# A change to a kernel

A Trainium2 kernel in raw Bass. Each change is traced through the code before it is run; then its result is given, and at the end why.

## The inputs

From the reference program:

~~~python
D_MODEL = 1024
BATCH = 1
SEQ = 256
DEPTH = 1
SSM_GROUP = 16
SSM_STATE = 64
SSM_WIDTH = D_MODEL // 2
SSM_GROUPS = SSM_WIDTH // SSM_GROUP
HEAD_DIM = 64
N_HEADS = D_MODEL // HEAD_DIM
N_KV = N_HEADS // 4
HPG = N_HEADS // N_KV
ATTN_WIDTH = N_HEADS * HEAD_DIM
KV_WIDTH = N_KV * HEAD_DIM
CMP_BLOCK = 32
CMP_STRIDE = 16
CMP_HIDDEN = 4 * HEAD_DIM
SLC_BLOCK = 64
SLC_TOPK = 16
WINDOW = 512
Q_CHUNK = 64
FORCED_SCORE = 1e4
IN_WIDTH = ATTN_WIDTH + 6 * KV_WIDTH + 3 * N_HEADS + SSM_WIDTH + 2 * D_MODEL
N_GROUPS = 4
EXP_PER_GROUP = 8
N_EXPERTS = N_GROUPS * EXP_PER_GROUP
TOPK_IN_GROUP = 2
D_EXPERT = D_MODEL // 4
MOE_BLOCK = 128
EPS = 1e-6
NEG = -1e30
GRID_W = 64
CTX_LEN = 256
NA_HEADS = 8
NA_WIN_R = 8
NA_WIN_C = 16
GQA_HEADS = 8
GQA_KV_HEADS = 2
Q_BLOCK = 128
ROPE_THETA = 10000.0
N_EXPERTS_2 = 32
TOP_K = 4
D_FF = D_MODEL
SWIGLU_LIMIT = 7.0
SWIGLU_ALPHA = 1.702
EXPERT_BLOCK = 128
NORM_EPS = 1e-6
NA_WIDTH = NA_HEADS * HEAD_DIM
IN_COLS = sum(IN_SPLITS)
def setup_inputs(seed=0):
    out = dict(first_inputs(seed))
    for name, value in second_inputs(seed + 1).items():
        if name != "x":
            out[name + "_2"] = value
    return out
def setup_inputs(seed=0):
    import zlib
    import numpy as np
    out = dict(_drawn_inputs(seed))
    spreads = {}
    factors = {'ada_b': 2.86,
     'norm1_g': 8.0,
     'ssm_lam_re': 8.0,
     'ssm_lam_im': 3.211,
     'ssm_log_dt': 3.302,
     'ssm_b_re': 4.525,
     'ssm_b_im': 6.224,
     'ssm_c_re': 5.281,
     'ssm_c_im': 4.282,
     'nsa_cmp_pos': 8.0,
     'norm2_g': 2.701,
     'moe_b_group': 8.0,
     'moe_b_expert': 7.041,
     'g_pre_mix_2': 2.766,
     'g_post_ffn_2': 4.008,
     'rpb_2': 4.691,
     'g_qnorm_2': 4.212,
     'g_knorm_2': 6.384,
     'b_router_2': 3.074,
     'b_gu_2': 8.0,
     'b_dn_2': 8.0}
    for name, (base, spread) in spreads.items():
        noise = np.random.default_rng([zlib.crc32(name.encode()), seed]).standard_normal(out[name].shape)
        drawn = base * np.exp(spread * noise) if base else spread * noise
        out[name] = __import__('jax').numpy.asarray(drawn.astype(out[name].dtype))
    for name, factor in factors.items():
        out[name] = (out[name] * factor).astype(out[name].dtype)
    return out
~~~

## The kernel

This version passes the check below. Parts that the changes do not touch are left out, as marked.

~~~python
from contextlib import ExitStack
import numpy as np
import concourse.bass as bass
from concourse import mybir
F32 = mybir.dt.float32
BF16 = mybir.dt.bfloat16
I32 = mybir.dt.int32
ALU = mybir.AluOpType
ACT = mybir.ActivationFunctionType
AX = mybir.AxisListType
P = 128
T = 256
# ... lines 13 to 19 left out
E = 32
GROUP = {1: 4, 2: 1}
SLOTS = {1: 32, 2: 64}
MORE = 32
MAXB = {n: 1 + (T - SLOTS[n]) // MORE for n in (1, 2)}
# ... lines 25 to 110 left out
class Counts:
    def __init__(self, known):
        self.known, self.names, self.values, self.n = known, {}, {}, {}
    def mark(self, sem, key):
        name = self.names[id(sem)]
# ... lines 116 to 118 left out
    def nth(self, sem, key):
        return 1 if self.known is None else self.known[self.names[id(sem)], key]
def program(nc, A, const, ssm, tables, out, known):
    counts = Counts(known)
    mark, nth = counts.mark, counts.nth
    with ExitStack() as ctx:
        def sb(name, shape, dt=F32):
            return ctx.enter_context(nc.sbuf_tensor(name, shape, dt))
        def sem(name):
            return ctx.enter_context(nc.semaphore(name))
        def signal(name):
            s = sem(name)
# ... lines 131 to 133 left out
        def cst(name, a=None, b=None):
            at, n = CONST[name]
            return K[:, at + (a or 0):at + (n if b is None else b)]
# ... lines 137 to 149 left out
        tab = sb("tables", [P, NTABLES])
# ... lines 151 to 159 left out
        ps = ctx.enter_context(nc.psum_tensor("ps", [P, 8, 512], F32))
# ... lines 161 to 212 left out
        blocks = [[hT[:, 4 * kv + c // 4, T + (c % 4) * 64:T + (c % 4 + 1) * 64] for c in range(16)] for kv in range(2)]
# ... lines 214 to 245 left out
        M = Lay()
        biasB = M(3072)
        bias16 = biasB[:, 0:1536].bitcast(BF16)
        bias32 = carve(4608, 3072)
        xsP, xsM = M(KD, P), M(KD, MORE)
        ohgF, ohgM = M(TT, P), M(TT, P)
        ohsF, ohsM = M(TT, P), M(TT, P)
        ohtF, ohtM = [M(T), M(T)], M(T)
        ysF, ysM = M(512), M(512)
        xsM1 = biasB[:, 0:1024].rearrange("p (k s) -> p k s", s=P)
        ysF1, ysM1 = biasB[:, 1024:2048], biasB[:, 2048:3072]
        glu = M(512)
# ... lines 258 to 263 stand in the diff
        lg = M(TT, 36)
        le = M(TT, E)
        Am = M(TT, E)
        Wt = M(TT, E + 4)
        sel = M(TT, E + 8)
        t1 = M(E * E)
        t2 = M(E * E)
        gx = M(TT, 8)
        m8 = M(TT, 8)
        rt = M(TT, 16)
        crow = M(4, E)
        tabI = sb("tabI", [1, 2, E], I32)
# ... lines 276 to 305 left out
        chunk(("glu", 0), wcols("ssm_w_glu", 0, 512, 512), 4, 512)
# ... lines 307 to 332 left out
        full = [sem(f"ring_full{s}") for s in range(RING)]
        freed = sem("ring_freed")
# ... lines 335 to 341 left out
        def load(sp, key, i, src, shape):
            if i >= RING:
                sp.wait_ge(freed, i - RING + 1)
            sp.dma_start(slot_ap(i, shape), src).then_inc(full[i % RING], 16)
        const_in = sem("constants_in")
        tables_in = sem("tables_in")
        ssm_loaded = sem("ssm_loaded")
        ctx_in = sem("ctx_in")
        bias_in = [sem("bias_in0"), sem("bias_in1")]
        biasb_in = sem("expert_biases_in")
        xin = sem("x_in")
        filled = signal("psum_filled")
        emptied = signal("psum_emptied")
        vemptied = signal("psum_emptied_by_vector")
        madeV = signal("made_by_vector")
        madeA = signal("made_by_scalar")
        blocks_made = sem("blocks_made")
        rows_made = sem("residual_rows_made")
        out_sem = sem("out_stored")
        STEPS = ("gather_onehot", "gathered", "xs", "spread_onehot", "spreadT", "spread", "hidden", "glu", "sig",
# ... lines 362 to 375 stand in the diff
                    first(it, u, g)
        block = ctx.enter_context(nc.Block())
        pending = [0]
        def mm(*a, start, stop, **k):
            ins = nc.tensor.matmul(*a, start=start, stop=stop, **k)
            if pending[0] and start and not stop:
                ins.then_inc(freed, pending[0])
# ... lines 383 to 385 left out
        def _(sp):
            sp.dma_start(K[:, :], const[:, :]).then_inc(const_in, 16)
            for i in range(n1):
                key, src, shape = chunks[i]
                load(sp, key, i, src, shape)
                if key == ("u", 0):
                    sp.dma_start(arena[:, 1024:2560], ssm).then_inc(ssm_loaded, 16)
                if i == RING - 1:
                    sp.dma_start(tab[:, :], tables).then_inc(tables_in, 16)
            def load_moe1(group, wait):
                for j in range(3 * GROUP[1]):
                    wait(j)
                    src = A["moe_w_" + ("gate", "up", "down")[j // 4]][bass.ds(group * 4 + j % 4, 1)].rearrange("e p c -> p (e c)")
# ... lines 399 to 415 stand in the diff
            def load_moe2(e, wait):
                for j in range(12):
                    i = moe2_at + j
                    wait(i, j)
                    if j < 8:
                        src = A["w_gu_2"][bass.ds(e, 1), j * P:(j + 1) * P, :].rearrange("e p c -> p (e c)")
                        sp.dma_start(ring[:, i % RING, :], src).then_inc(full[i % RING], 16)
                    else:
                        src = A["w_dn_2"][bass.ds(e, 1), (j - 8) * 256:(j - 7) * 256, :].rearrange("e (k p) c -> p (e k) c", p=P)
                        sp.dma_start(slot_ap(i, (2, D)), src).then_inc(full[i % RING], 16)
            def free2(e, j):
                if j == 7:
                    sp.wait_ge(s2["hidden"], e)
                elif j == 11:
                    sp.wait_ge(s2["down"], e)
                else:
                    sp.wait_ge(used2, 10 * e - 10 + (j + 1 if j < 7 else j))
            load_moe2(0, lambda i, j: sp.wait_ge(freed, n1 + i - RING - front2_at + 1))
            with sp.Fori(1, E) as e:
                load_moe2(e, lambda i, j: free2(e, j))
            for tt in range(TT):
                for h in range(2):
                    sp.wait_ge(madeV, nth(madeV, ("out", tt, h)))
                    sp.dma_start(out[tt * P:(tt + 1) * P, h * 512:(h + 1) * 512], scaled[:, tt, h, :]).then_inc(out_sem, 16)
            sp.wait_ge(out_sem, 16 * TT * 2)
        @block.gpsimd
        def _(g):
            g.wait_ge(madeA, nth(madeA, "cols"))
            for kv in range(2):
                g.wait_ge(emptied, nth(emptied, ("p1", 6 + kv)))
                for c in range(16):
                    b = blocks[kv][c]
# ... lines 448 to 455 left out
            for tt in range(TT):
                if tt == 1:
                    g.wait_ge(filled, nth(filled, ("S", 2, 3)))
                for h in range(8):
                    for r in range(2):
                        row = 2 * tt + r
                        src = bass.AP(tensor=A["rpb_2"].tensor, offset=h * 465 + (7 - row) * 31 + 15 - 63,
# ... lines 463 to 475 left out
        def _(pe):
# ... lines 477 to 480 left out
            def transpose(dst, src):
                return nc.tensor.transpose(dst, src, ident[0:src.shape[0], 0:src.shape[0]])
# ... lines 483 to 651 left out
            def scores(n, i, u):
# ... lines 653 to 684 left out
                last.then_inc(filled, mark(filled, ("S", n, i)))
            def turned(n, i, u):
# ... lines 687 to 757 left out
            def gate_products(n):
                for i in range(gate_at[0], gate_at[0] + n):
                    group, m, k = i // (2 * KD), i // KD % 2, i % KD
                    if i % (2 * KD) == 0:
                        gate_at[1] = weights(pe, gate_keys[group])
                        if group % 8 == 0:
                            pe.wait_ge(madeV, nth(madeV, ("constant", 1 + group // 8)))
                        else:
                            pe.wait_ge(emptied, nth(emptied, ("gate", group - 1)))
                    last = mm(ps[:, 7, m * T:(m + 1) * T], gate_at[1][:, k, m * P:(m + 1) * P], hT[:, k, 0:T], start=k == 0, stop=k == KD - 1)
                    if i % (2 * KD) == 2 * KD - 1:
                        last.then_inc(filled, mark(filled, ("gate", group)))
                        freeing()
                gate_at[0] += n
            def attention(n, units):
                scores(n, 0, units[0])
                scores(n, 1, units[1])
                router_constant(n)
                turned(n, 0, units[0])
                for i, u in enumerate(units):
                    if i + 2 < len(units):
                        if n == 2 and units[i + 2] == ("na", 0, 1):
                            pe.wait_ge(madeV, nth(madeV, ("bias", 1)))
                        scores(n, i + 2, units[i + 2])
                    gate_products(128 * (i + 1) // len(units) - 128 * i // len(units))
                    if i + 1 < len(units):
                        turned(n, i + 1, units[i + 1])
# ... lines 785 to 789 left out
            w = weights(pe, ("glu", 0))
# ... lines 791 to 857 left out
            def gather_group(s, onehot):
                for k in range(KD):
                    for tt in range(TT):
                        last = mm(ps[:, 2 * (k // 4), (k % 4) * P:(k % 4 + 1) * P], hN[:, tt, k * P:(k + 1) * P], onehot[:, tt, :],
                                  start=tt == 0, stop=tt == 1)
                last.then_inc(s["gathered"], 1)
            def gather(s, xs_onehot):
# ... lines 865 to 868 left out
                last.then_inc(s["gathered"], 1)
            def gather_half(s, onehot, half, bank=0):
# ... lines 871 to 874 left out
                last.then_inc(s["gathered"], 1)
            def spread_turn(s, onehot, bank, at):
                for tt in range(TT):
                    last = transpose(ps[:, bank, at + tt * P:at + (tt + 1) * P], onehot[:, tt, :])
                last.then_inc(s["spreadT"], 1)
            def scatter_group(s, ys, onehotT):
                for k in range(KD):
                    last = mm(ps[:, 4 + k // 2, (k % 2) * T:(k % 2 + 1) * T], ys[:, k * P:(k + 1) * P], onehotT,
                              start=False, stop=False, skip_group_check=True)
                last.then_inc(s["scattered"], 1)
            def scatter(s, ys, onehotT):
                for tt in range(TT):
                    for h in range(2):
                        r = 64 * h
# ... lines 889 to 895 stand in the diff
            def group_tile(it, u, j, shape):
# ... lines 897 to 911 stand in the diff
                for half in range(2):
                    for f in range(2):
                        for x in range(4):
                            last = mm(ps[32 * x:32 * x + 32, 3 * half, :], actT[:, f, x * 32:(x + 1) * 32],
                                      w[x][:, f, half * 512:(half + 1) * 512], start=f == 0, stop=f == 1)
                last.then_inc(s["down"], 1)
            def rows2(e, j):
# ... lines 919 to 921 left out
            def hidden2(e, u, s, xs):
                for n in range(2):
                    for r in range(2):
                        mm(ps[64 * r:64 * r + 64, 1 + n, :], esel16[u][0:96], bias16[0:96, n * D + r * 512:n * D + (r + 1) * 512],
                           start=True, stop=False)
                for k in range(KD):
                    w = rows2(e, k)
                    for n in range(2):
                        for r in range(2):
                            last = mm(ps[64 * r:64 * r + 64, 1 + n, :], xs[:, k, :], w[:, n, r * 512:(r + 1) * 512],
                                      start=False, stop=k == KD - 1)
                    if k == KD - 1:
                        last.then_inc(s["hidden"], 1)
                    else:
                        last.then_inc(used2, 1)
            def down2(e, u, s):
                for r in range(2):
                    mm(ps[64 * r:64 * r + 64, 3, :], esel16[u][0:96], bias16[0:96, 2048 + r * 512:2048 + (r + 1) * 512], start=True, stop=False)
                for f in range(8):
                    w = rows2(e, 8 + f // 2)
                    for r in range(2):
                        last = mm(ps[64 * r:64 * r + 64, 3, :], actT[:, f % 4, (f // 4) * 64:(f // 4 + 1) * 64],
# ... lines 944 to 946 left out
                last.then_inc(s["down"], 1)
            def hidden_strips(e, u, s, xs):
                for n in range(2):
                    for x in range(4):
                        mm(ps[32 * x:32 * x + 32, 1 + n, 0:256], esel16[u][0:96, 0:MORE],
                           bias16[0:96, n * D + x * 256:n * D + (x + 1) * 256], start=True, stop=False)
                for k in range(KD):
                    w = rows2(e, k)
                    for n in range(2):
                        for x in range(4):
                            last = mm(ps[32 * x:32 * x + 32, 1 + n, 0:256], xs[:, k, :], w[:, n, x * 256:(x + 1) * 256],
                                      start=False, stop=k == KD - 1)
                last.then_inc(s["hidden"], 1)
            def down_strips(e, u, s):
                for h in range(2):
                    mm(ps[64 * h:64 * h + 32, 3, :], esel16[u][0:96, 0:MORE], bias16[0:96, 2048 + h * 512:2560 + h * 512], start=True, stop=False)
                for i in range(4):
                    w = [rows2(e, 8 + (4 * part + i) // 2) for part in range(2)]
                    for q in range(4):
                        h, f = q // 2, 4 * (q % 2) + i
                        last = mm(ps[32 * q:32 * q + 32, 3, :], actT[:, f % 2, (f // 2) * MORE:(f // 2 + 1) * MORE],
                                  w[q % 2][:, f % 2, h * 512:(h + 1) * 512], start=f == 4, stop=i == 3)
# ... lines 969 to 1006 stand in the diff
                run_experts(pe, 1, further, first, begin)
                pe.wait_ge(s["ys"], E // GROUP[1] + 1)
                pe.wait_ge(s["spread"], E // GROUP[1] + 1)
                scatter_group(s, ysF1, ohtF[1])
            def moe2():
                s, x = S[2, "first"], S[2, "more"]
                def further(it, u, e, q, b):
                    pe.wait_ge(s["ys"], e + 1)
                    pe.wait_ge(x["gather_onehot"], q + 1)
                    gather(x, ohgM[:, :, 0:MORE])
# ... lines 1017 to 1023 stand in the diff
                    down_strips(e, u, x)
                    pe.wait_ge(x["ys"], q + 1)
                    pe.wait_ge(x["spread"], q + 1)
                    scatter(x, ysM, ohtM)
                def first(it, u, e):
                    hidden2(e, u, s, xsP[:, :, u * SLOTS[2]:(u + 1) * SLOTS[2]])
                    if u == 0:
                        pe.wait_ge(s["gather_onehot"], it + 2)
                        gather_half(s, ohgF, 0)
                    pe.wait_ge(s["ys"], e + 1)
                    scatter(s, ysF, ohtF[(u + 1) % 2])
                    if u == 1:
# ... lines 1036 to 1042 stand in the diff
                def begin(it, u, e):
                    pe.wait_ge(s["xs"], it * 2 + 2)
                    pe.wait_ge(s["spread"], e + 1)
                    pe.wait_ge(s["spread_onehot"], e + 1)
                pe.wait_ge(s["gather_onehot"], 1)
                for half in range(2):
                    gather_half(s, ohgF, half, 3 * half)
                pe.wait_ge(madeV, nth(madeV, ("tables", 2)))
                run_experts(pe, 2, further, first, begin)
                pe.wait_ge(s["ys"], E + 1)
                pe.wait_ge(s["spread"], E + 1)
                scatter(s, ysF, ohtF[1])
# ... lines 1055 to 1174 left out
        def _(act_):
            a = nc.scalar.activation
            act_.dma_start(hN[:, :, :], A["x"].rearrange("(a p) d -> p a d", p=P)).then_inc(xin, 16)
            def copy(dst, src, scale=1.0):
                return a(dst, src, ACT.Copy, scale=scale)
            def sqrt(key, dst):
                act_.wait_ge(madeV, nth(madeV, ("var", key)))
                a(dst, dst, ACT.Sqrt).then_inc(madeA, mark(madeA, ("std", key)))
# ... lines 1183 to 1193 left out
            a(csil[:, :], cols[:, 0, 104:128], ACT.Sigmoid).then_inc(madeA, mark(madeA, "cols"))
# ... lines 1195 to 1206 left out
            def mod_rows(g):
                act_.wait_ge(filled, nth(filled, ("mod rows", g)))
                copy(mod_row.rearrange("p a b -> p (a b)"), ps[:, 3, :]).then_inc(emptied, mark(emptied, ("mod rows", g)))
# ... lines 1210 to 1261 left out
            for i, (n, c, _) in enumerate(IN1):
                if n in ("u", "q"):
                    dst = (uT if n == "u" else qT)[:, 2 * c:2 * c + 2, :]
                    take(lambda b: copy(dst, two(b), 0.125 if n == "q" else 1.0))
                elif n in ("kslc", "kwin"):
                    dst = kslc if n == "kslc" else kwin
# ... lines 1268 to 1281 left out
                else:
                    take(lambda b: copy((vslc if n == "vslc" else vwin)[:, :, :], two(b)))
# ... lines 1284 to 1290 left out
            take(lambda b: a(gates[:, :, :], b[:, 0:96].rearrange("p (a b) -> p a b", a=2), ACT.Sigmoid))
# ... lines 1292 to 1298 left out
            copy(hid.rearrange("p a b -> p (a b)"), ps[:, 1, 0:256]).then_inc(madeA, mark(madeA, "hid"))
# ... lines 1300 to 1302 left out
            copy(kcT, ps[:, 0, 0:60])
            copy(vcN[0:NCMP, :, :].rearrange("p a b -> p (a b)"), ps[0:NCMP, 1, 0:256]).then_inc(madeA, mark(madeA, "kc"))
# ... lines 1305 to 1327 left out
            def turned(n, i, u):
# ... lines 1329 to 1331 left out
                if nk == 16:
                    last = copy(pt[0:NCMP, 0:4 * P], ps[0:NCMP, 4, :])
                else:
                    w = ns * nk
                    last = copy(pt[:, 0:w], ps[:, 4:6, :].rearrange("p a b -> p (a b)")[:, 0:w])
                last.then_inc(madeA, mark(madeA, ("PT", n, i)))
            def outs(n, i, u):
                if n == 1:
# ... lines 1340 to 1343 left out
                    last = copy(oT[:, 2 * g:2 * g + 2, tt * P:(tt + 1) * P], ps[:, 6, 0:2 * P].rearrange("p (a b) -> p a b", a=2))
                else:
# ... lines 1346 to 1350 left out
                    last = copy(o2[:, at:at + 4, tt * P:(tt + 1) * P], ps[:, 6, :].rearrange("p (h t) -> p h t", t=P))
                last.then_inc(emptied, mark(emptied, ("O", n, i)))
            gate_at = [0]
            def gate_products(n):
                for i in range(gate_at[0], gate_at[0] + n):
                    if i % (2 * KD) == 2 * KD - 1:
                        group = i // (2 * KD)
                        c, x = group // 2 % 4, group % 2
                        act_.wait_ge(filled, nth(filled, ("gate", group)))
                        dst = mgd[:, 2 * c:2 * c + 2, :] if x == 0 else hT[:, 2 * c:2 * c + 2, T:2 * T]
                        copy(dst, ps[:, 7, :].rearrange("p (m t) -> p m t", t=T)).then_inc(emptied, mark(emptied, ("gate", group)))
                gate_at[0] += n
            def attention(n, units):
                exp(n, 0, units[0])
                exp(n, 1, units[1])
                turned(n, 0, units[0])
                for i, u in enumerate(units):
                    if i + 2 < len(units):
                        exp(n, i + 2, units[i + 2])
                    gate_products(128 * (i + 1) // len(units) - 128 * i // len(units))
                    if i + 1 < len(units):
                        turned(n, i + 1, units[i + 1])
                    outs(n, i, u)
            def sigmoids(key):
                act_.drain()
                a(mgd[:, :, :], mgd[:, :, :], ACT.Sigmoid)
                a(hT[:, :, T:2 * T], hT[:, :, T:2 * T], ACT.Sigmoid).then_inc(madeA, mark(madeA, key))
            def moe_front(n):
# ... lines 1379 to 1387 left out
                if n == 2:
                    act_.wait_ge(filled, nth(filled, "gain row"))
                    for h in range(2):
                        last = copy(grow[:, h, :], ps[:, 5 + h, :])
# ... lines 1392 to 1398 left out
            def moe(n):
                s, x = S[n, "first"], S[n, "more"]
                gs, sh = scales[n]
                def half_out(s, half, dst, bank):
                    for k in range(4):
                        d = 4 * half + k
                        last = a(dst[:, d, :], ps[:, bank, k * P:(k + 1) * P], ACT.Identity, scale=gs[:, d:d + 1], bias=sh[:, d:d + 1])
                    last.then_inc(s["xs"], 1)
                def block_of(s, q, onehotT, second=None):
# ... lines 1408 to 1429 stand in the diff
                else:
# ... lines 1431 to 1438 stand in the diff
                last = a(sgl[:, m, :, :].rearrange("p a b -> p (a b)"), ps[:, m, :], ACT.Sigmoid)
            last.then_inc(madeA, mark(madeA, "ysig"))
            sigmoids("gates")
            moe_front(1)
            moe(1)
            act_.wait_ge(ctx_in, 16)
            for tt in range(TT):
                a(hflat[:, (2 + tt) * D:(3 + tt) * D], ctxN[:, tt, :], ACT.Square, accum_out=rn[:, tt:tt + 1])
# ... lines 1447 to 1481 left out
            for h in range(2):
                def kv_b(b):
                    copy(kbN[:, 2 * h:2 * h + 2, :], two(b)[:, :, 0:P])
                    return copy(vbN[:, 2 * h:2 * h + 2, :], two(b)[:, :, P:2 * P])
                take2(kv_b)
            for c in range(2):
                take2(lambda b: copy(qbN[:, :, c * 256:(c + 1) * 256], two(b)))
            sqrt("heads", rn[:, 0:24])
            for m in range(4):
                take2(lambda b: copy(kaT[:, m, :], b))
            for c in range(2):
                for h in range(2):
                    take2(lambda b: copy(vN[:, 2 * h:2 * h + 2, c * 256:(c + 1) * 256], two(b)))
            for c in range(2):
                take2(lambda b: copy(qaT[:, 2 * c:2 * c + 2, :], two(b), 0.125))
            act_.wait_ge(filled, nth(filled, "qbT"))
            for n in range(2):
                last = copy(qbT[:, 2 * n:2 * n + 2, :], two(ps[:, 4 + n, :]), 0.125)
            act_.wait_ge(filled, nth(filled, "kbT"))
            copy(kbT[0:64, 0, :], ps[0:64, 6, :])
            copy(kbT[64:128, 1, :], ps[64:128, 6, :])
            copy(kbT[64:128, 0, :], ps[64:128, 7, :])
            copy(kbT[0:64, 1, :], ps[0:64, 7, :]).then_inc(emptied, mark(emptied, "kbT"))
# ... lines 1505 to 1527 left out
        def _(v):
# ... lines 1529 to 1534 left out
            def rms(key, bank, dst, n=D):
                v.wait_ge(filled, nth(filled, ("ss", key)))
                ts(dst, ps[:, bank, 0:T], 1.0 / n, EPS, ALU.mult, ALU.add).then_inc(madeV, mark(madeV, ("var", key)))
                v.wait_ge(madeA, nth(madeA, ("std", key)))
                V.reciprocal(dst, dst)
                v.drain()
            def modulate(dst, src, r, gs, sh, key):
                for k in range(KD):
                    last = stt(dst[:, k, :], src[:, k, :], gs[:, k:k + 1], r, ALU.mult, ALU.mult)
                if sh is not None:
                    v.drain()
                    for k in range(KD):
                        last = ts(dst[:, k, :], dst[:, k, :], sh[:, k:k + 1], None, ALU.add)
# ... lines 1548 to 1661 left out
            def maxima(n, i, u):
                v.wait_ge(filled, nth(filled, ("S", n, i)))
# ... lines 1664 to 1666 left out
                dst = stat[:, i % 2, 0:ns].rearrange("p (a s) -> p a s", a=2)
                V.tensor_reduce(dst, sc[:, :, :, 0:m], AX.X, ALU.max, negate=True).then_inc(madeV, mark(madeV, ("mx", n, i)))
# ... lines 1669 to 1688 left out
            def attention(n, units):
                maxima(n, 0, units[0])
                maxima(n, 1, units[1])
                router_constant(n)
                normalise(n, 0, units[0])
                for i, u in enumerate(units):
                    if i + 1 < len(units):
                        normalise(n, i + 1, units[i + 1])
                    if n == 2 and i == 6:
                        bias(1)
                    if i + 2 < len(units):
                        maxima(n, i + 2, units[i + 2])
# ... lines 1701 to 1711 left out
            def clear_tables(n):
# ... lines 1713 to 1715 left out
                V.memset(ohtF[1], 0.0)
# ... lines 1717 to 1801 left out
            def block_tables(n):
                N = E if n == 2 else E // 4
                cnt = ps[0:1, 1, 384:384 + E]
                c0, c1 = crow[0:1, 0, 0:N], crow[0:1, 1, 0:N]
                if n == 1:
                    step(V.tensor_reduce(c1, cnt.rearrange("o (p x) -> o p x", x=4), AX.X, ALU.max))
                    cnt = c1
                step(ts(c0, cnt, 1.0 / MORE, (-SLOTS[n] - 0.5) / MORE + 0.5, ALU.mult, ALU.add))
# ... lines 1810 to 1815 stand in the diff
            def shares(n):
                v.wait_ge(madeA, nth(madeA, ("exp", n)))
                step(tt_(Wt[:, :, 0:E], Wt[:, :, 0:E], Am[:, :, :], ALU.mult))
                V.tensor_reduce(rt[:, :, 10], Wt[:, :, 0:E], AX.X, ALU.add)
                if n == 1:
                    step(V.tensor_reduce(rt[:, :, 11], rt[:, :, 0:4], AX.X, ALU.add))
                    step(tt_(rt[:, :, 10], rt[:, :, 10], rt[:, :, 11], ALU.mult))
# ... lines 1823 to 1826 left out
            def moe(n):
                s, x = S[n, "first"], S[n, "more"]
                def of_slots(slots):
                    return slots[:, None, None, :].broadcast_to([P, TT, 4, SLOTS[1]])
                def of_group(table, g):
                    return table[:, :, bass.ds(g * 4, 4)][:, :, :, None].broadcast_to([P, TT, 4, SLOTS[1]])
                def gather_onehot(s, dst, g, slots, pair=1):
                    if n == 1:
                        last = tt_(dst.rearrange("p a (x s) -> p a x s", s=SLOTS[1]), of_slots(slots), of_group(sel, g), ALU.is_equal)
                    else:
                        for x in range(pair):
                            for tt in range(TT):
                                m = slots.shape[1]
                                last = ts(dst[:, tt, x * m:(x + 1) * m], slots, sel[:, tt, bass.ds(g + x, 1)], None, ALU.is_equal)
                    last.then_inc(s["gather_onehot"], 1)
                def spread_onehot(s, dst, g, slots):
                    if n == 1:
                        d4 = dst.rearrange("p a (x s) -> p a x s", s=SLOTS[1])
                        step(tt_(d4, of_slots(slots), of_group(sel, g), ALU.is_equal))
                        last = tt_(d4, d4, of_group(Wt, g), ALU.mult)
                    else:
                        for tt in range(TT):
                            m = slots.shape[1]
                            for x in range(P // m):
                                e = bass.ds(g, 1)
                                last = ts(dst[:, tt, x * m:(x + 1) * m], slots, sel[:, tt, e], Wt[:, tt, e],
                                          ALU.is_equal, ALU.mult)
                    last.then_inc(s["spread_onehot"], 1)
                gs, sh = scales[n]
                def xs_out(s, dst):
                    src = ps[:, 3, 0:KD * MORE].rearrange("p (k s) -> p k s", s=MORE)
                    step(tt_(dst, src, each(gs, MORE), ALU.mult))
                    tt_(dst, dst, each(sh, MORE), ALU.add).then_inc(s["xs"], 1)
                def pair_out(s, dst, half=0, bank=0):
                    for k in range(4):
                        d = 4 * half + k
                        last = ts(dst[:, d, :], ps[:, bank, k * P:(k + 1) * P], gs[:, d:d + 1], sh[:, d:d + 1], ALU.mult, ALU.add)
                    last.then_inc(s["xs"], 1)
                def ys_out(s, dst, dst1):
                    if n == 1:
                        V.tensor_copy(dst1[:, 0:512], ps[:, 0, :])
                        V.tensor_copy(dst1[:, 512:1024], ps[:, 3, :]).then_inc(s["ys"], 1)
                    else:
                        V.tensor_copy(dst, ps[:, 3, :]).then_inc(s["ys"], 1)
                def select(dst, e):
# ... lines 1872 to 1878 stand in the diff
                        tt_(lin[:, 0:w], ps[:, 1, w:2 * w], glu[:, 0:w], ALU.mult)
                    else:
                        ts(glu[:, 0:w], ps[:, 1, 0:w], 7.0, None, ALU.min).then_inc(s["glu"], 1)
                        ts(lin[:, 0:w], ps[:, 2, 0:w], 7.0, -7.0, ALU.min, ALU.max)
                        v.drain()
# ... lines 1884 to 1890 stand in the diff
                    gather_onehot(x, ohgM, e, slots)
                    spread_onehot(x, ohsM, e, slots)
                    v.wait_ge(x["gathered"], q + 1)
                    pair_out(x, xsM1) if n == 1 else xs_out(x, xsM)
# ... lines 1895 to 1910 stand in the diff
                    v.wait_ge(s["down"], e + 1)
                    ys_out(s, ysF, ysF1)
# ... lines 1913 to 1918 stand in the diff
                shares(n)
                spread_onehot(s, ohsF, 0, slots0)
                v.wait_ge(s["gathered"], n)
                if n == 1:
                    pair_out(s, xsP, 0, 0)
# ... lines 1924 to 1930 stand in the diff
            V.reciprocal(rn[:, 4:6], rn[:, 4:6]).then_inc(madeV, mark(madeV, "ctx r"))
            v.wait_ge(filled, nth(filled, "moe1"))
            for c in range(4):
                for k in (2 * c, 2 * c + 1):
                    last = stt(xT[:, k, :], ps[:, 4 + k // 2, (k % 2) * T:(k % 2 + 1) * T], mod1[:, 40 + k:41 + k], xT[:, k, :], ALU.mult, ALU.add)
                last.then_inc(madeV, mark(madeV, ("moe1 out", c)))
            V.memset(crow[:, 3, 2:3], 0.0).then_inc(madeV, mark(madeV, ("shift", 2)))
# ... lines 1938 to 2024 left out
def kernel(**inputs):
# ... lines 2026 to 2034 left out
    tables = dict(zip(("constants_dram", "ssm_dram", "tables_dram"), packed(views)))
    arrays.update(tables)
    known = None
    for _ in range(2):
# ... lines 2039 to 2041 left out
        const, ssm, tab = [nc.dram_tensor(name, a.shape, F32, kind="ExternalInput").ap() for name, a in tables.items()]
# ... lines 2043 to 2046 left out
~~~

## The check

Each version is built for the chip and then run in the instruction-level simulator with its race detector on. The run must end, and the outputs must be finite and agree with the reference within bounds. A version can fail by a data race, a semaphore race, a deadlock, NaN or inf, wrong values, a read of memory that it has not written, or a refusal by the build. The simulator fills memory that was never written with NaN and refuses most reads of bytes that still belong to an earlier tile. The race detector takes semaphore waits and drains, with what follows from them, as order. Queue order serves between TensorE's matmuls and transposes, except in the row-tile case below; on another engine it does not order a compute instruction's write after an earlier compute instruction's read, whatever the distance. It also counts as data races, when nothing orders them, two engines on one PSUM bank and 32-partition quadrant, reads included; two matmuls from different row tiles of one tiling mode into one bank and quadrant; and two Pool instructions in which different Q7 cores both read or both write the same 16 partitions, the cores being counted from each operand's start partition. A wait on an engine's compute instruction covers its earlier compute instructions. Most reads of SBUF or PSUM bytes last written under another tensor's name are refused, padding included.

## Change 1, to the kernel above

~~~diff
--- before.py
+++ after.py
@@ -258,6 +258,7 @@
         lin = M(512)
         sg = M(512)
         act = M(512)
+        act_more = M(256)
         actT = M(4, P)
         esel16 = [M(SLOTS[2] // 2).bitcast(BF16), M(SLOTS[2] // 2).bitcast(BF16)]
         zero16 = M(256).bitcast(BF16)
@@ -362,14 +363,16 @@
                  "act", "turned", "actT", "down", "ys", "scattered")
         S = {(n, kind): {x: sem(f"moe{n}_{kind}_{x}") for x in STEPS} for n in (1, 2) for kind in ("first", "more")}
         used2 = sem("moe2_rows_used")
-        gates_used = sem("moe1_gate_weights_used")
         def run_experts(eng, n, further, first, begin=lambda *_: None):
             with eng.Fori(0, E // GROUP[n] // 2) as it:
                 for u in range(2):
                     g = it * 2 + u
+                    if n == 1:
+                        begin(it, u, g)
                     more = eng.value_load(tabI[0:1, 0, bass.ds(g, 1)], min_val=0, max_val=MAXB[n] - 1)
                     before = eng.value_load(tabI[0:1, 1, bass.ds(g, 1)], min_val=0, max_val=E * (MAXB[n] - 1))
-                    begin(it, u, g)
+                    if n == 2:
+                        begin(it, u, g)
                     with eng.If(more > 0):
                         with eng.Fori(0, more) as b:
                             further(it, u, g, before + b, b + 1)
@@ -399,17 +402,26 @@
                     i = moe1_at + j
                     sp.dma_start(ring[:, i % RING, :], src).then_inc(full[i % RING], 16)
             s1, s2 = S[1, "first"], S[2, "first"]
-            def free1(j, groups):
-                sp.wait_ge((gates_used, s1["hidden"], s1["down"])[j // 4], groups)
+            def free1(j, groups, blocks):
+                if j == 0:
+                    sp.wait_ge(s1["hidden"], groups)
+                    sp.wait_ge(S[1, "more"]["hidden"], blocks + 1)
+                elif j == 8:
+                    sp.wait_ge(s1["down"], groups)
+            def blocks_until(group):
+                return sp.value_load(tabI[0:1, 0, bass.ds(group + 8, 1)], min_val=0, max_val=E * (MAXB[1] - 1))
             load_moe1(0, lambda j: sp.wait_ge(freed, moe1_at + j - RING + 1))
+            sp.wait_ge(madeV, nth(madeV, ("tables", 1)))
             with sp.Fori(1, E // 4) as group:
-                load_moe1(group, lambda j: free1(j, group))
+                blocks = blocks_until(group - 1)
+                load_moe1(group, lambda j: free1(j, group, blocks))
+            blocks = blocks_until(E // 4 - 1)
             for i in range(n1, len(chunks)):
                 key, src, shape = chunks[i]
                 at = index[key]
                 if at - RING < front2_at:
                     groups, j = divmod(at - RING - moe1_at, 3 * GROUP[1])
-                    free1(j, groups + 1)
+                    free1(j, groups + 1, blocks)
                 else:
                     sp.wait_ge(freed, n1 + at - RING - front2_at + 1)
                 sp.dma_start(slot_ap(at, shape), src).then_inc(full[at % RING], 16)
@@ -889,7 +901,7 @@
                         last = mm(ps[:, 4 + 2 * tt + h, :], onehotT[r:r + 64, tt * P:(tt + 1) * P], ys[r:r + 64, :],
                                   start=False, stop=False, skip_group_check=True)
                 last.then_inc(s["scattered"], 1)
-            def act_turn(n, s):
+            def act_turn(n, s, act):
                 for j in range(n):
                     last = transpose(ps[:, 3, j * P:(j + 1) * P], act[:, j * P:(j + 1) * P])
                 last.then_inc(s["turned"], 1)
@@ -897,15 +909,13 @@
                 i = moe1_at + 3 * GROUP[1] * u + j
                 pe.wait_ge(full[i % RING], it * 32 + 16 * (i // RING + 1))
                 return slot_ap(i, shape)
-            def hidden_group(it, u, s, xs, first):
+            def hidden_group(it, u, s, xs):
                 for n in range(2):
                     w = [group_tile(it, u, 4 * n + x, (KD, 256)) for x in range(4)]
                     for k in range(KD):
                         for x in range(4):
                             last = mm(ps[32 * x:32 * x + 32, 1, n * 256:(n + 1) * 256], xs[:, k, x * 32:(x + 1) * 32],
                                       w[x][:, k, :], start=k == 0, stop=k == KD - 1)
-                    if n == 0 and first:
-                        last.then_inc(gates_used, 1)
                 last.then_inc(s["hidden"], 1)
             def down_group(it, u, s):
                 w = [group_tile(it, u, 8 + x, (2, D)) for x in range(4)]
@@ -969,38 +979,40 @@
                 last.then_inc(s["down"], 1)
             def moe1():
                 s, x = S[1, "first"], S[1, "more"]
+                def begin(it, u, p):
+                    pe.wait_ge(s["xs"], p * 2 + 2)
+                    hidden_group(it, u, s, xsP)
+                    pe.wait_ge(s["gather_onehot"], p + 2)
+                    pe.wait_ge(s["ys"], p + 1)
+                    gather_group(s, ohgF)
+                    pe.wait_ge(s["spread"], p + 1)
+                    pe.wait_ge(s["spread_onehot"], p + 1)
+                    spread_turn(s, ohsF, 3, T)
                 def further(it, u, p, q, b):
-                    pe.wait_ge(s["ys"], p + 1)
+                    pe.wait_ge(s["xs"], p * 2 + 4)
                     pe.wait_ge(x["gather_onehot"], q + 1)
                     gather_group(x, ohgM)
+                    pe.wait_ge(s["act"], p + 1)
                     pe.wait_ge(x["xs"], q * 2 + 2)
-                    hidden_group(it, u, x, xsM1, False)
+                    hidden_group(it, u, x, xsM1)
+                    pe.wait_ge(s["spread"], p + 2)
                     pe.wait_ge(x["spread_onehot"], q + 1)
                     spread_turn(x, ohsM, 3, T)
                     pe.wait_ge(x["act"], q + 1)
-                    act_turn(2, x)
+                    act_turn(2, x, act_more)
                     pe.wait_ge(x["actT"], q + 1)
                     pe.wait_ge(x["spread"], q + 1)
                     down_group(it, u, x)
                     pe.wait_ge(x["ys"], q + 1)
                     scatter_group(x, ysM1, ohtM)
                 def first(it, u, p):
-                    hidden_group(it, u, s, xsP, True)
-                    pe.wait_ge(s["gather_onehot"], p + 2)
-                    pe.wait_ge(s["ys"], p + 1)
-                    gather_group(s, ohgF)
-                    pe.wait_ge(s["spread_onehot"], p + 1)
-                    spread_turn(s, ohsF, 3, T)
                     pe.wait_ge(s["act"], p + 1)
-                    act_turn(2, s)
+                    act_turn(2, s, act)
                     scatter_group(s, ysF1, ohtF[(u + 1) % 2])
                     pe.wait_ge(s["actT"], p + 1)
                     pe.wait_ge(s["spread"], p + 2)
                     pe.wait_ge(s["xs"], p * 2 + 4)
                     down_group(it, u, s)
-                def begin(it, u, p):
-                    pe.wait_ge(s["xs"], p * 2 + 2)
-                    pe.wait_ge(s["spread"], p + 1)
                 pe.wait_ge(s["gather_onehot"], 1)
                 gather_group(s, ohgF)
                 pe.wait_ge(madeV, nth(madeV, ("tables", 1)))
@@ -1017,7 +1029,7 @@
                     pe.wait_ge(x["xs"], q + 1)
                     hidden_strips(e, u, x, xsM)
                     pe.wait_ge(x["act"], q + 1)
-                    act_turn(2, x)
+                    act_turn(2, x, act)
                     pe.wait_ge(x["spread_onehot"], q + 1)
                     spread_turn(x, ohsM, 1, 0)
                     pe.wait_ge(x["actT"], q + 1)
@@ -1036,7 +1048,7 @@
                         pe.wait_ge(s["xs"], it * 2 + 3)
                         gather_half(s, ohgF, 1)
                     pe.wait_ge(s["act"], e + 1)
-                    act_turn(4, s)
+                    act_turn(4, s, act)
                     spread_turn(s, ohsF, 1, 0)
                     pe.wait_ge(s["actT"], e + 1)
                     down2(e, u, s)
@@ -1408,22 +1420,37 @@
                     if second is not None:
                         act_.wait_ge(s["hidden"], q)
                         half_out(s, 0, xsP, 0)
-                    if n == 1 and s is x:
+                    if n == 1:
                         act_.wait_ge(s["gathered"], q)
                         half_out(s, 1, xsM1, 2)
                     w = 512 if n == 2 and s is not x else 256
                     act_.wait_ge(s["glu"], q)
                     a(sg[:, 0:w], glu[:, 0:w], ACT.Sigmoid, scale=1.702 if n == 2 else 1.0).then_inc(s["sig"], 1)
-                    if n == 1 and s is not x:
-                        act_.wait_ge(s["gathered"], q + 1)
-                        half_out(s, 1, xsP, 2)
-                    act_.wait_ge(s["turned"], q)
-                    copy(actT.rearrange("p a b -> p (a b)")[:, 0:w], ps[:, 3, 0:w]).then_inc(s["actT"], 1)
+                    if n == 1:
+                        spread_out(s, q, onehotT)
+                    turned_out(s, q, w)
                     if second is not None:
                         act_.wait_ge(s["gathered"], second * 2 + 4)
                         half_out(s, 1, xsP, 0)
+                    if n == 2:
+                        spread_out(s, q, onehotT)
+                def turned_out(s, q, w):
+                    act_.wait_ge(s["turned"], q)
+                    copy(actT.rearrange("p a b -> p (a b)")[:, 0:w], ps[:, 3, 0:w]).then_inc(s["actT"], 1)
+                def spread_out(s, q, onehotT):
                     act_.wait_ge(s["spreadT"], q)
                     copy(onehotT, ps[:, 3, T:2 * T] if n == 1 else ps[:, 1, 0:T]).then_inc(s["spread"], 1)
+                def begin(it, u, e):
+                    act_.wait_ge(s["glu"], e + 1)
+                    a(sg[:, 0:256], glu[:, 0:256], ACT.Sigmoid).then_inc(s["sig"], 1)
+                    act_.wait_ge(s["gathered"], e + 2)
+                    half_out(s, 1, xsP, 2)
+                    spread_out(s, e + 1, ohtF[u % 2])
+                def first(it, u, e):
+                    if n == 1:
+                        turned_out(s, e + 1, 256)
+                    else:
+                        block_of(s, e + 1, ohtF[u % 2], it if u == 1 else None)
                 if n == 2:
                     act_.wait_ge(s["gathered"], 1)
                     half_out(s, 0, xsP, 0)
@@ -1431,8 +1458,11 @@
                     act_.wait_ge(s["gathered"], 1)
                     half_out(s, 1, xsP, 2)
                 act_.wait_ge(madeV, nth(madeV, ("tables", n)))
-                run_experts(act_, n, lambda it, u, e, q, b: block_of(x, q + 1, ohtM),
-                            lambda it, u, e: block_of(s, e + 1, ohtF[u % 2], it if n == 2 and u == 1 else None))
+                further = lambda it, u, e, q, b: block_of(x, q + 1, ohtM)
+                if n == 1:
+                    run_experts(act_, 1, further, first, begin)
+                else:
+                    run_experts(act_, 2, further, first)
             attention(1, units1)
             act_.wait_ge(filled, nth(filled, "z"))
             for m in range(2):
@@ -1810,6 +1840,8 @@
                 step(ts(c0, c0, MAGIC, None, ALU.add))
                 step(ts(c0, c0, -MAGIC, 0.0, ALU.add, ALU.max))
                 step(V.tensor_tensor_scan(c1, cst("ones", 0, N)[0:1], c0, 0.0, ALU.mult, ALU.add))
+                if n == 1:
+                    V.tensor_copy(tabI[0:1, 0, 8:8 + N], c1)
                 step(tt_(c1, c1, c0, ALU.subtract))
                 V.tensor_copy(tabI[0:1, 0, 0:N], c0)
                 V.tensor_copy(tabI[0:1, 1, 0:N], c1).then_inc(madeV, mark(madeV, ("tables", n)))
@@ -1872,7 +1904,7 @@
                     V.tensor_copy(dst[0:96], cst("third")[0:96, bass.ds(e, 1)].broadcast_to([96, SLOTS[2]]))
                 def units(s, q):
                     w = 512 if n == 2 and s is not x else 256
-                    v.wait_ge(s["hidden"], q)
+                    v.wait_ge(s["hidden"], q + 1 if n == 1 and s is x else q)
                     if n == 1:
                         V.tensor_copy(glu[:, 0:w], ps[:, 1, 0:w]).then_inc(s["glu"], 1)
                         v.drain()
@@ -1884,7 +1916,8 @@
                         stt(lin[:, 0:w], lin[:, 0:w], 1.0, glu[:, 0:w], ALU.add, ALU.mult)
                     v.drain()
                     v.wait_ge(s["sig"], q)
-                    tt_(act[:, 0:w], lin[:, 0:w], sg[:, 0:w], ALU.mult).then_inc(s["act"], 1)
+                    dst = act_more if n == 1 and s is x else act
+                    tt_(dst[:, 0:w], lin[:, 0:w], sg[:, 0:w], ALU.mult).then_inc(s["act"], 1)
                 slots0 = cst("time", 1, SLOTS[n] + 1)
                 def further(it, u, e, q, b):
                     slots = cst("time", 1)[:, bass.ds(b * MORE + (SLOTS[n] - MORE), MORE)]
@@ -1895,16 +1928,19 @@
                     units(x, q + 1)
                     v.wait_ge(x["down"], q + 1)
                     ys_out(x, ysM, ysM1)
-                def first(it, u, e):
+                def begin(it, u, e):
                     units(s, e + 1)
-                    if n == 1:
-                        v.wait_ge(s["gathered"], e + 2)
-                        pair_out(s, xsP)
-                        gather_onehot(s, ohgF, e + 2, slots0)
-                    else:
-                        select(esel16[(u + 1) % 2], e + 1)
+                    v.wait_ge(s["gathered"], e + 2)
+                    pair_out(s, xsP)
+                    gather_onehot(s, ohgF, e + 2, slots0)
                     v.wait_ge(s["spreadT"], e + 1)
                     spread_onehot(s, ohsF, e + 1, slots0)
+                def first(it, u, e):
+                    if n == 2:
+                        units(s, e + 1)
+                        select(esel16[(u + 1) % 2], e + 1)
+                        v.wait_ge(s["spreadT"], e + 1)
+                        spread_onehot(s, ohsF, e + 1, slots0)
                     if n == 2 and u == 1:
                         v.wait_ge(s["gathered"], it * 2 + 4)
                         gather_onehot(s, ohgF, it * 2 + 4, slots0, 2)
@@ -1913,6 +1949,8 @@
                 gather_onehot(s, ohgF, 0, slots0, 1 if n == 1 else 2)
                 V.memset(rt[:, :, 13:14], 0.0).then_inc(s["ys"], 1)
                 V.memset(crow[:, 3, 0:1], 0.0).then_inc(s["spread"], 1)
+                if n == 1:
+                    V.memset(crow[:, 3, 1:2], 0.0).then_inc(x["hidden"], 1)
                 block_tables(n)
                 if n == 2:
                     select(esel16[0], 0)
@@ -1924,7 +1962,10 @@
                 else:
                     pair_out(s, xsP, 1, 3)
                 gather_onehot(s, ohgF, n, slots0, n)
-                run_experts(v, n, further, first)
+                if n == 1:
+                    run_experts(v, 1, further, first, begin)
+                else:
+                    run_experts(v, 2, further, first)
             moe_front(1)
             moe(1)
             v.wait_ge(madeA, nth(madeA, "ctx std"))
~~~

### Trace

1. The hunks, in order.
   - `act_more = M(256)` is a new SBUF buffer.
   - `run_experts` calls `begin` before the table loads when n is 1, and `gates_used` goes.
   - SP: `free1` now waits on first and "more" `hidden`, then `down`. `blocks_until` reads `tabI[0, group + 8]`.
   - PE: `act_turn` takes its source. `hidden_group` loses `first`. moe1 `begin`, `further` and `first` are rearranged over banks 0, 1, 2 and 3.
   - PE moe2 passes `act` to `act_turn` in two calls.
   - ACT: `block_of` is split into `spread_out` and `turned_out`. For n of 1 the spread copy comes before the `turned` copy, and there is a new `begin`.
   - DVE: `block_tables` adds a copy of `c1` into `tabI[0, 8:16]`. `units` waits `q + 1` on x hidden and writes `act_more`. `begin` and `first` are split, and a memset adds one to x hidden.

2. Space: `act_more` adds 1 KiB per partition. The total cannot be formed from the printed lines. DVE writes it in `units(x)` before `x["act"]`, and PE reads it after `pe.wait_ge(x["act"], q + 1)`. Its first read is covered.

3. Ring. `load_moe1` uses `i = moe1_at + j` for every group, and `group_tile` counts 32 per trip plus 16 per `i // RING`, so the passing code implies 12 slots. For group 1, j=0 waits s hidden ≥ 1 and x hidden ≥ blocks(0)+1, and j=8 waits down ≥ 1. For group 7, they are 7, blocks(6)+1 and 7. Up tiles j=4..7 follow the j=0 wait on the same SP stream. The last `down` of a group is that of `first`, after every further down on PE. After the loop, `at - RING` starts at group 7, j=0, if front2 follows 96 tiles, so `groups + 1` is 8. The reuse of weight slots is closed.

4. Can the x hidden count be met by the wrong increment? DVE adds 1 before `block_tables`; PE adds only after waiting for `("tables", 1)`. The first x block makes it 2, and `units(x, 1)` waits 2. With blocks=0, SP waits 1, and it has already waited for the tables. This closes.

5. The `tabI` indices: N is 8 for n=1, so the new copy fills 8:16, and `blocks_until(7)` reads 15. The value is the inclusive scan, at most 8·7=56, against a bound of 32·7=224. SP's last load precedes the weight DMAs that PE needs before moe2, so the later overwrite for n=2 lies behind that chain. Indices and lifetime hold.

6. The new copy's neighbours on DVE are:
   `step(V.tensor_tensor_scan(c1, ...))`
   `V.tensor_copy(tabI[0:1, 0, 8:8 + N], c1)`
   `step(tt_(c1, c1, c0, ALU.subtract))`
   The copy reads `crow[0:1, 1, 0:8]` and the subtract writes those same 32 bytes. Does anything order them? `step` receives an instruction already issued, so whatever it adds comes after the subtract; its body is left out. The copy stands outside `step`, with no drain, increment or wait behind it. By the check, queue order on DVE does not order a write after an earlier read. The Trainium skill's VectorE page likewise says the pipeline drain is a start gap and not a visibility fence. This is an unordered read and write on `c1`, executed once on every run.

7. PE `begin`, p=0. hidden writes bank 1 after xs ≥ 2. The gather writes banks 0 and 2 after ys ≥ 1. `spread_turn(s, ohsF, 3, T)` writes bank 3 columns 256:512 after spread ≥ 1. At p=1, ys ≥ 2 covers DVE's reads of banks 0 and 3, and spread ≥ 2 covers ACT's copy. These entries are ordered.

8. Bank 3 afterwards, p=0, no further block. ACT `begin` does sig, `half_out` from bank 2, then `copy(onehotT, ps[:, 3, T:2 * T])` with spread reaching 2. PE `first` waits only `pe.wait_ge(s["act"], p + 1)` and then transposes into `ps[:, 3, 0:256]`. Does act ≥ 1 imply that ACT's copy is finished? DVE raises act after `v.wait_ge(s["sig"], q)`, and sig precedes the spread copy on ACT. So act says nothing of the copy. PE's `pe.wait_ge(s["spread"], p + 2)` comes only after `act_turn` and the scatter. ACT reading columns 256:512 and PE writing columns 0:256 of bank 3, all partitions, are unordered. The skill's PSUM page states that such a pair collides even at disjoint columns of one bank and quadrant.

9. Did the old order cover this? Previously ACT copied `turned` first and the spread copy after it, so both reads followed `act_turn`. The swap for n=1 removed that. For p=7 the same gap stands. If a further block runs, its `pe.wait_ge(s["spread"], p + 2)` covers the first stream, but its own `act_turn(2, x, act_more)` waits only x act, with x spread awaited later. The same conflict appears in either branch.

10. Remaining places. Further gather waits xs ≥ 2p+4, covering both halves out of banks 0 and 2. Further hidden waits s act ≥ p+1, covering DVE's bank 1 reads. DVE `begin` waits gathered p+2, which PE gives before its spread wait. PE's spread ≥ p+2 is given by ACT in `begin`, and no cycle appears. moe2 keeps its old order.

11. Weighing: no hang or wrong value is visible. Two ordering faults stand. The copy and overwrite of `c1` in `block_tables(1)` comes first and is certain; the bank 3 overlap follows in the first expert group. Both are of the same class, so the forecast is a reported data race.

Verdict before the run: it fails with a data race (chance of passing: 4 in 100).

### Result

The version failed with a data race.

~~~text
PsumBankConflict: PSUM bank conflict (core 0): PE WRITE(ps) and the earlier Activation READ(ps) both use PSUM bank 3, partitions 0-31, and nothing orders them: the earlier instruction is Activation instruction #279 and engine PE is only synchronized with Activation instructions through #278.
Prior Instruction I-4984 : ACT Activation wait:S[moe1_more_spreadT]>=R[Activation_tmp_4974] out=[dt.float32@arena_set+5888:[[16100, 128], [1, 256]]] in=[dt.float32@ps_set+1792:[[4096, 128], [1, 256]], 0, 1, 0] func=ActivationFunctionType.Copy  update:S[moe1_more_spread]++1
Current Instruction I-2428 :  PE Matmult wait:S[moe1_more_act]>=R[PE_tmp_2326] out=[dt.float32@ps_set+1536:[[4096, 128], [1, 128]]] in=[dt.float32@consts_set:[[1876, 128], [1, 128]], dt.float32@arena_set+9216:[[16100, 128], [1, 128]]] start_tensor_calc=True stop_tensor_calc=True is_transpose=True tile_size=(128, 128) tile_position=(0, 0) 
~~~

## Trying a fix

Steps 8 and 9 found it: I-4984 is the "more" spread copy reading bank 3 from 1792, I-2428 the turn of `act_more` into 1536. Both turns need the `spread` wait first. Step 6's `c1` copy, unreported here, gets `step` too.

~~~diff
--- before.py
+++ after.py
@@ -1000,7 +1000,7 @@
                     spread_turn(x, ohsM, 3, T)
                     pe.wait_ge(x["act"], q + 1)
+                    pe.wait_ge(x["spread"], q + 1)
                     act_turn(2, x, act_more)
                     pe.wait_ge(x["actT"], q + 1)
-                    pe.wait_ge(x["spread"], q + 1)
                     down_group(it, u, x)
                     pe.wait_ge(x["ys"], q + 1)
@@ -1008,8 +1008,8 @@
                 def first(it, u, p):
                     pe.wait_ge(s["act"], p + 1)
+                    pe.wait_ge(s["spread"], p + 2)
                     act_turn(2, s, act)
                     scatter_group(s, ysF1, ohtF[(u + 1) % 2])
                     pe.wait_ge(s["actT"], p + 1)
-                    pe.wait_ge(s["spread"], p + 2)
                     pe.wait_ge(s["xs"], p * 2 + 4)
                     down_group(it, u, s)
@@ -1842,5 +1842,5 @@
                 step(V.tensor_tensor_scan(c1, cst("ones", 0, N)[0:1], c0, 0.0, ALU.mult, ALU.add))
                 if n == 1:
-                    V.tensor_copy(tabI[0:1, 0, 8:8 + N], c1)
+                    step(V.tensor_copy(tabI[0:1, 0, 8:8 + N], c1))
                 step(tt_(c1, c1, c0, ALU.subtract))
                 V.tensor_copy(tabI[0:1, 0, 0:N], c0)
~~~

The last `spread` increment that each turn waits for sits on the ACT copy itself, so both turns now follow the bank 3 read. ACT needs only `spreadT`, `glu` and `gathered`, all raised before the turn, so no cycle appears. The counts are unchanged. `step` likely adds a drain between the `c1` read and its overwrite. The remaining risk is a later conflict that this stop hid, in the shared buffers or in the counts that SP waits on; the printed lines show none. Chance of passing: 82 in 100.

The patched version passed the check.

The run confirms that moving both waits orders the bank 3 accesses without a deadlock; the patched version was not run on a chip. This cures the fault and keeps the change. It gives up the overlap of each turn, and of the scatter that follows the first stream's turn, with ACT's spread copy. The `step` hunk is a guess at a left-out body, was not tested alone, and is likely more order than the check asks for here, as the failing run passed `block_tables(1)` unreported.

## Why change 1 failed

The rule that decides is in the message and on the Trainium skill's PSUM page: two engines on one bank and quadrant collide even at disjoint columns. ACT's old order, the `turned` wait ahead of the spread copy, protected both turns. The page records error 1004 and mostly wrong data in a colliding read, and the ACT access here is a read, so a chip run whose accesses overlap would be harmed (not run).

The trace in hindsight. Steps 8 and 9 decided it. Step 9's further-block pair is the reported one; step 8's first-stream pair is real by the code, though no message names it, and the patched version orders both.

Step 6's pair, "an unordered read and write on `c1`, executed once on every run", drew no report: the failing run had passed `block_tables(1)` when it stopped in a further block, and no race on `c1` was reported. What excuses the pair from a report is not printed; the step took it that whatever `step` adds comes after the subtract, while the bodies of `step` and `tt_` are both left out. The patched version wraps the copy, so its pass does not settle the point. Step 11 is false in "comes first and is certain": the first conflict reported is bank 3. What a chip does with the `c1` pair stays open.

To carry over. When a PSUM read is moved ahead of another on the reading engine, check that the writer's wait reaches the moved read and not merely an earlier instruction of that engine, comparing by bank and quadrant instead of by columns.
